# A change to a kernel

A Trainium2 kernel in raw Bass. Each change is traced through the code before it is run; then its result is given, and at the end why.

## The inputs

From the reference program:

~~~python
D_MODEL = 1024
BATCH = 1
SEQ = 256
DEPTH = 2
N_A_LAYERS = DEPTH // 2
N_B_LAYERS = DEPTH - N_A_LAYERS
LRU_WIDTH = D_MODEL
LRU_HEADS = 8
LRU_BLOCK = LRU_WIDTH // LRU_HEADS
CONV_WIDTH = 4
LRU_C = 8.0
HEAD_DIM = 64
N_HEADS = D_MODEL // HEAD_DIM
N_KV_GROUPS = 4
HEADS_PER_GROUP = N_HEADS // N_KV_GROUPS
CMP_BLOCK = 32
CMP_STRIDE = 16
CMP_HIDDEN = 256
SLC_BLOCK = 64
SLC_TOPK = 16
N_LOCAL_BLOCKS = 2
WINDOW = 512
Q_BLOCK = 128
ROPE_THETA = 10000.0
FFN_HIDDEN = ((8 * D_MODEL // 3 + 255) // 256) * 256
EPS = 1e-6
NEG = -1e30
FORCE = 1e30
HGRN_HEADS = 4
HGRN_HEAD_DIM = 128
HGRN_WIDTH = HGRN_HEADS * HGRN_HEAD_DIM
HGRN_CHUNK = 64
SB_HEADS = 8
SB_HEAD_DIM = 64
SB_WIDTH = SB_HEADS * SB_HEAD_DIM
SB_BLOCK = 128
FFN_DIM = 3584
N_EXPERTS = 8
TOP_K = 2
RMS_EPS = 1e-6
IN_WIDTH = 4 * HGRN_WIDTH + 3 * SB_WIDTH + 2 * D_MODEL
_drawn_inputs = setup_inputs
def setup_inputs(seed=0):
    out = dict(first_inputs(seed))
    for name, value in second_inputs(seed + 1).items():
        if name != "x":
            out[name + "_2"] = value
    return out
def setup_inputs(seed=0):
    import zlib
    import numpy as np
    out = dict(_drawn_inputs(seed))
    spreads = {}
    factors = {'a_norm': 3.064,
     'a_gate_b': 8.0,
     'kv_norm': 5.099,
     'k_norm': 5.017,
     'cmp_pos': 5.136,
     'cmp_b1': 6.709,
     'cmp_b2': 5.374,
     'b_norm': 6.486,
     'b_gate_b': 8.0,
     'q_norm': 6.794,
     'mix_norm_2': 5.081,
     'hgrn_lb_logits_2': 4.311,
     'hgrn_out_norm_2': 6.547,
     'ffn_norm_2': 9.887,
     'final_norm_2': 7.449}
    for name, (base, spread) in spreads.items():
        noise = np.random.default_rng([zlib.crc32(name.encode()), seed]).standard_normal(out[name].shape)
        drawn = base * np.exp(spread * noise) if base else spread * noise
        out[name] = __import__('jax').numpy.asarray(drawn.astype(out[name].dtype))
    for name, factor in factors.items():
        out[name] = (out[name] * factor).astype(out[name].dtype)
    return out
~~~

## The kernel

This version passes the check below. Parts that the changes do not touch are left out, as marked.

~~~python
from contextlib import ExitStack
import numpy as np
import concourse.bass as bass
from concourse import mybir
F32 = mybir.dt.float32
F32R = mybir.dt.float32r
I32 = mybir.dt.int32
U8 = mybir.dt.uint8
ACT = mybir.ActivationFunctionType
ALU = mybir.AluOpType
AX = mybir.AxisListType
P = 128
S = 256
M = S // P
D = 1024
KD = D // P
EPS = 1e-6
NEG = -1e30
SLOT = 4096
HD, NH, NG = 64, 16, 4
# ... lines 21 to 29 left out
FB = 512
# ... lines 31 to 33 left out
E = 8
GIVE_BANKS = [5, 6, 7, 2]
ITEMS = 12
MIN_ITEMS = 2 * S // P
NBB = F_B // FB
# ... lines 39 to 115 left out
    def take(self, eng):
        self.n += 1
        eng.wait_ge(self.filled, self.n)
        return self.banks[(self.n - 1) % len(self.banks)]
def weight_plan():
    plan, fills = {}, [0, 0, 0]
# ... lines 122 to 126 left out
        plan[key] = (s, fills[s])
# ... lines 128 to 131 left out
        plan[name] = [((nxt + kind) % 3, fills[(nxt + kind) % 3]) for kind in range(3)]
# ... lines 133 to 152 left out
    for layer in range(2):
# ... lines 154 to 164 left out
def build(nc, A, out, dbg=None):
    plan, order = weight_plan()
    ctx = ExitStack()
    with ctx:
        def sbuf(name, shape, dt=F32, stack=ctx):
            return stack.enter_context(nc.sbuf_tensor(name, shape, dt))
        def sem(name):
            return ctx.enter_context(nc.semaphore(name))
        x = sbuf("x", [P, M, D])
        xn = sbuf("xn", [P, M, D])
        with ExitStack() as st:
            uT = sbuf("uT", [P, KD, S], stack=st)
            raw = sbuf("raw", [P, 3, SLOT], stack=st)
        uh = sbuf("uh", [P, KD, S], F32R)
        raw_low = sbuf("raw_low", [P, 3, SLOT], F32R)
        const = sbuf("const", [P, CONST_F32.shape[1]])
# ... lines 181 to 186 stand in the diff
        def col(name, i=0, n=1):
            return cols[:, COL[name] + i:COL[name] + i + n]
        with ExitStack() as st:
# ... lines 190 to 198 left out
        with ExitStack() as st:
            wh = sbuf("wh", [P, 3, SLOT], F32R, stack=st)
            wl = sbuf("wl", [P, 3, SLOT], F32R, stack=st)
            with ExitStack() as inner:
                xmh = sbuf("xmh", [P, KD, P], F32R, stack=inner)
                xml = sbuf("xml", [P, KD, P], F32R, stack=inner)
                xg = sbuf("xg", [P, D], stack=inner)
# ... lines 206 to 209 left out
            hb = sbuf("hb", [P, FB], stack=st)
            hh = sbuf("hh", [P, FB], F32R, stack=st)
            hl = sbuf("hl", [P, FB], F32R, stack=st)
# ... lines 213 to 219 stand in the diff
            qn = sbuf("qn", [P, M, D], stack=st)
            tmp_a = sbuf("tmp_a", [P, D], stack=st)
            tmp_b = sbuf("tmp_b", [P, D], stack=st)
# ... lines 223 to 232 left out
            qT = sbuf("qT", [P, NH, S], stack=st)
# ... lines 234 to 269 left out
        rt = uT[:, 3:6, :].rearrange("p a b -> p (a b)")
        R_, at = {}, 0
        for name, w in [("logit", M * E), ("above", M * E * E), ("equal", M * E * E), ("rank", M * E), ("sel", 3 * E), ("pos", 3 * E),
# ... lines 273 to 279 stand in the diff
        pick, pickw = uT[:, 0:1, :].rearrange("p a (m t) -> p (a m) t", m=M), uT[:, 1:2, :].rearrange("p a (m t) -> p (a m) t", m=M)
# ... lines 281 to 288 stand in the diff
        bc_in = sem("bc_in")
        x_in = sem("x_in")
        w2_in, masks_in, wr_in, ye_in, final_in = sem("w2_in"), sem("masks_in"), sem("wr_in"), sem("ye_in"), sem("final_in")
        q_zeroed, o_filled, o_read = sem("q_zeroed"), sem("o_filled"), sem("o_read")
        kvc_out, kvc_in = sem("kvc_out"), sem("kvc_in")
        stage = sem("stage")
        dve_order, act_order = sem("dve_order"), sem("act_order")
        v_filled, v_read = sem("v_filled"), sem("v_read")
        a_filled, a_read = sem("a_filled"), sem("a_read")
        s_filled, s_read = sem("s_filled"), sem("s_read")
        norm_sq, norm_ms, norm_rt, norm_xn = sem("norm_sq"), sem("norm_ms"), sem("norm_rt"), sem("norm_xn")
# ... lines 300 to 305 left out
        first_high, first_low = sem("first_high"), sem("first_low")
# ... lines 307 to 316 left out
        sel_ready, lmax_ready, lexp_ready = sem("sel_ready"), sem("lmax_ready"), sem("lexp_ready")
        wh_full = [sem(f"wh_full{s}") for s in range(3)]
        wl_full = [sem(f"wl_full{s}") for s in range(3)]
# ... lines 320 to 329 stand in the diff
        out_ready, out_sent = sem("out_ready"), sem("out_sent")
        block = ctx.enter_context(nc.Block())
        marks = {}
        half_used = {}
        freed = {}
        class Side:
# ... lines 336 to 347 left out
            def barrier(self, name):
                self.n += 1
                marks[name] = self.n
                self.eng.drain().then_inc(stage, 1)
                self.eng.wait_ge(stage, 3 * self.n)
            def see(self, s, by=1):
                self.counts[s.name] = self.counts.get(s.name, 0) + by
                self.eng.wait_ge(s, self.counts[s.name])
            def link(self, ins, order):
                self.counts["order"] = self.counts.get("order", 0) + 1
                ins.then_inc(order, 1)
                self.eng.wait_ge(order, self.counts["order"])
# ... lines 360 to 363 left out
        def half_view(layer, q, store=raw):
# ... lines 365 to 370 left out
        MOE_B, MOE_U = 12 + NBB, 24 + 2 * NBB
# ... lines 372 to 374 left out
        def load_rows(eng, g):
            at = 0
            for name, r in ROWS[g]:
                eng.dma_start(rowbuf[at:at + r, g, :], flat_view(A[name]).rearrange("(r q) -> r q", q=P)).then_inc(rows_in[g], 16)
                at += r
        @block.tensor
        def _(pe):
# ... lines 382 to 665 left out
            def mixer(layer):
                norm(split="normalised")
                tiles = {t: ("mix_in", layer, t) for t in range(11)}
# ... lines 669 to 707 left out
                def sb_keep(h):
# ... lines 709 to 717 left out
                    mm(ps[:, b, S:S + P], ident, C("neg_not_before"), start=False, stop=True).then_inc(a_filled, 1)
# ... lines 719 to 790 left out
                for t in range(2):
                    for c in range(2):
                        half_natural(me.v, Q_OUT + 2 * t + c)
                    released(("mix_out", layer, t), me.v)
                drained(me.v)
            me.barrier("mix0")
# ... lines 797 to 803 stand in the diff
            turned = []
            for j in range(4):
                ring = (me.v, me.a)[j % 2]
# ... lines 807 to 812 left out
            pe.wait_ge(wr_in, 16)
# ... lines 814 to 823 left out
            mm(ps[:, b, 0:3 * E], C("before"), R_["sel"], start=True, stop=False)
            mm(ps[:, b, E:3 * E].rearrange("p (a e) -> p a e", e=E), C("one"), sel[:, 0:1, :].to_broadcast([P, 2, E]),
               start=False, stop=False)
            mm(ps[:, b, 2 * E:3 * E], C("one"), sel[:, 1, :], start=False, stop=True).then_inc(v_filled, 1)
# ... lines 828 to 836 stand in the diff
                    t = tr(ps[:, 5 + k // 4, (k % 4) * P:(k % 4 + 1) * P], xg[:, k * P:(k + 1) * P], ident)
                t.then_inc(picked, 1)
            def turn_weighted():
# ... lines 840 to 843 left out
            def give_back():
                pe.wait_ge(pickT_ready, 1)
                pe.wait_ge(hl_ready, MOE_U + NBB * n)
                pe.wait_ge(ye_taken, n + 1)
                pe.wait_ge(ye_half, 1)
                for m in range(M):
                    for half in range(2):
                        mm(ps[:, GIVE_BANKS[2 * m + half], :], pickT[:, m * P:(m + 1) * P],
                           ye[:, half * FB:(half + 1) * FB], start=True, stop=True).then_inc(put_done, 1)
# ... lines 853 to 859 left out
            def item(it, last=False):
                B, U = it * NBB + MOE_B, it * NBB + MOE_U
# ... lines 862 to 864 left out
                step(B + (NBB - 1), U + (NBB - 1), mid=turn_weighted if last else lambda: turn_tokens(it))
                if last:
                    turn(U + (NBB - 1), FB)
# ... lines 868 to 879 stand in the diff
            pe.wait_ge(items_ready, 1)
            n = pe.value_load(rti[0:1, 0:1], min_val=MIN_ITEMS, max_val=ITEMS)
            with pe.Fori(0, n - 1) as it:
# ... lines 883 to 885 left out
        def _(act):
# ... lines 887 to 891 left out
            def high_parts(g, off):
                for j in range(4):
                    b = me.s.take(act)
                    for kk_ in range(2):
                        k = 2 * j + kk_
                        dst = xh[:, k, :] if g != "mix_norm_2" else uh[:, k, :]
                        t = fn(dst, ps[:, b, kk_ * S:(kk_ + 1) * S], ACT.Copy, scale=col(g, off + k))
                    t.then_inc(norm_h, 1)
            def norm(g=None, ready=None):
                for m in range(M):
                    fn(xn[:, m, :], x[:, m, :], ACT.Square, accum_out=small[:, m:m + 1]).then_inc(norm_sq, 1)
                me.see(norm_ms)
                fn(small[:, 4:6], small[:, 2:4], ACT.Sqrt).then_inc(norm_rt, 1)
# ... lines 905 to 915 left out
            norm([(uT, "a_norm", 0)], ready=lambda: act.wait_ge(v_read, 1))
            me.see(lam_abs)
            fn(lam[:, 1, :], lam[:, 0, :], ACT.Exp, scale=-1.0).then_inc(lam_exp, 1)
            for f in range(KD):
# ... lines 920 to 922 left out
                act.nop().then_inc(a_read, 1)
            act.nop().then_inc(ri_ready, 1)
# ... lines 925 to 928 left out
            fn(th[:], th[:], ACT.Sqrt, scale=-1.0).then_inc(sq_ready, 1)
# ... lines 930 to 933 left out
            act.nop().then_inc(yg_ready, 1)
# ... lines 935 to 938 left out
            def high(name, kind, b, U, n):
# ... lines 940 to 942 left out
                fn(wh[:, kind, 0:n], raw[:, s, 0:n], ACT.Copy).then_inc(wh_full[kind], 1)
            def arrived_first(name, kind):
                s, f = plan[name][kind]
                act.wait_ge(slot_full[s], 16 * (f + 1))
            def silu(u, w, root=1.0):
                act.wait_ge(g_done, u + 1)
                wait(h_ready, u)
                fn(sg[:, 0:w], ps[:, 0, 0:w], ACT.Silu, scale=root).then_inc(sg_ready, 1)
            def high_h(u, w):
                act.wait_ge(t_done, u + 1)
                wait(d_done, u)
                fn(hh[:, 0:w], ps[:, 2, 0:w], ACT.Copy).then_inc(hh_ready, 1)
            def ffn(name, g, off):
# ... lines 956 to 960 left out
                fn(wh[:, 0, 0:n], raw[:, plan[name][0][0], 0:n], ACT.Copy).then_inc(first_high, 1)
                fn(wh[:, 0, n:], raw[:, plan[name][0][0], n:], ACT.Copy).then_inc(wh_full[0], 1)
                high(name, 1, 0, U0, SLOT)
                for m in range(M):
                    fn(xn[:, m, :], x[:, m, :], ACT.Square, accum_out=small[:, m:m + 1]).then_inc(norm_sq, 1)
                me.see(norm_ms)
                fn(small[:, 4:6], small[:, 2:4], ACT.Sqrt).then_inc(norm_rt, 1)
# ... lines 968 to 989 left out
            for t in range(3):
                b = me.a.take(act)
                fn(kvn[:, 1, t * 512:(t + 1) * 512], ps[:, b, :], ACT.Copy).then_inc(a_read, 1)
                if t == 0:
                    marks["kvc_a"] = me.a.n
                if t == 2:
                    act.wait_ge(a_read, me.a.n)
                    act.nop().then_inc(kvn_ready, 1)
            def root(n, rows=P):
                me.see(ms_ready)
                fn(stat[0:rows, 1, 0:n], stat[0:rows, 0, 0:n], ACT.Sqrt).then_inc(root_ready, 1)
            for _ in range(2 * M):
                root(NG)
            for t in range(2):
                b = me.a.take(act)
                fn(qn[:, 1, t * 512:(t + 1) * 512], ps[:, b, :], ACT.Copy).then_inc(a_read, 1)
            act.wait_ge(a_read, me.a.n)
            act.nop().then_inc(qn_ready, 1)
            for m in range(M):
                root(NH)
            b = me.a.take(act)
# ... lines 1011 to 1017 stand in the diff
                    c0 = NCMP + w * S + m * P
                    fn(kT[:, :, c0:c0 + P], ps[:, b, :].rearrange("p (g t) -> p g t", g=NG), ACT.Copy).then_inc(a_read, 1)
            b = me.a.take(act)
# ... lines 1021 to 1026 stand in the diff
                    for p0 in (0, HD):
                        heads = qT[p0:p0 + HD, 8 * j:8 * j + 8, m * P:(m + 1) * P].rearrange("p (c a) t -> p c a t", a=2)
                        t = fn(heads[:, :, p0 // HD, :], ps[p0:p0 + HD, b, :].rearrange("p (c t) -> p c t", c=4), ACT.Copy)
# ... lines 1030 to 1040 left out
            def turned(i, m):
                b = me.a.take(act)
                n = 2 * (m + 1) * P
                fn(pT[:, i % 2, 0:n], ps[:, b, 0:n], ACT.Copy).then_inc(a_read, 1)
                b = me.a.take(act)
                fn(pcT[0:NCMP, i % 2, :], ps[0:NCMP, b, 0:P], ACT.Copy).then_inc(a_read, 1)
# ... lines 1047 to 1054 left out
            me.barrier("ffn1")
            ffn("ffn1", "f_norm", KD)
            def mixer(layer):
                def high_half(q):
                    arrived(act, half_key(layer, q))
                    if q >= 2:
                        act.wait_ge(*half_used[layer, q - 2])
                    fn(wmh[:, q % 2], half_view(layer, q), ACT.Copy).then_inc(mh_ready, 1)
# ... lines 1063 to 1078 left out
                act.nop().then_inc(qh_ready, 1)
# ... lines 1080 to 1089 left out
                for c in range(4):
                    b = me.a.take(act)
                    fn(sqT[:, c, :], ps[:, b, 0:S], ACT.Copy, scale=HD ** -0.5).then_inc(a_read, 1)
# ... lines 1093 to 1103 left out
                for i in range(HALVES):
# ... lines 1105 to 1108 left out
                    dst, c0 = dests[j]
                    b = me.a.take(act)
                    fn(dst[:, :, c0 + c * HW:c0 + (c + 1) * HW], ps[:, b, :].rearrange("p (m n) -> p m n", m=M),
                       ACT.Copy).then_inc(a_read, 1)
# ... lines 1113 to 1125 left out
                fn(small[:, 24:32], small[:, 16:24], ACT.Sqrt).then_inc(ort_ready, 1)
                high_half(Q_OUT)
                high_half(Q_OUT + 1)
                for m in range(M):
                    b = me.a.take(act)
                    fn(oaT[:, :, m * P:(m + 1) * P], ps[:, b, :].rearrange("p (k t) -> p k t", k=4), ACT.Copy).then_inc(a_read, 1)
                for j in range(4):
                    b = me.s.take(act)
                    fn(uh[:, 2 * j:2 * j + 2, :].rearrange("p k t -> p (k t)"), ps[:, b, :], ACT.Copy).then_inc(norm_h, 1)
# ... lines 1135 to 1138 left out
            me.barrier("ffn2")
# ... lines 1140 to 1142 left out
            me.barrier("moe")
            for j in (1, 3):
                b = me.a.take(act)
                for kk_ in range(2):
# ... lines 1147 to 1167 stand in the diff
                t.then_inc(xh_ready, 1)
            def item(it, last=False):
                U = it * NBB + MOE_U
# ... lines 1171 to 1187 left out
                if last:
                    act.wait_ge(pickT_done, 1)
                    fn(pickT, ps[:, 7, 0:S], ACT.Copy).then_inc(pickT_ready, 1)
                    high_h(u, FB)
                    fn(small[:, 40:41], small[:, 2:3], ACT.Sqrt)
                    act.wait_ge(d_done, u + 1)
# ... lines 1194 to 1200 stand in the diff
            high("moe", 1, 1, MOE_U + 1, SLOT)
            act.wait_ge(items_ready, 1)
            n = act.value_load(rti[0:1, 0:1], min_val=MIN_ITEMS, max_val=ITEMS)
# ... lines 1204 to 1206 left out
            for m in range(M):
                me.see(x_final)
                fn(xn[:, 1, :], x[:, m, :], ACT.Square, accum_out=small[:, m:m + 1]).then_inc(fin_sq, 1)
                me.see(fin_ms)
                fn(small[:, 4 + m:5 + m], small[:, 2 + m:3 + m], ACT.Sqrt).then_inc(fin_rt, 1)
        @block.vector
        def _(dve):
# ... lines 1214 to 1216 left out
            def norm(g=None):
                me.norms += 1
                me.see(norm_sq, M)
                v.tensor_scalar(small[:, 2:4], small[:, 0:2], 1.0 / D, EPS, ALU.mult, ALU.add).then_inc(norm_ms, 1)
                me.see(norm_rt)
                link(v.reciprocal(small[:, 6:8], small[:, 4:6]))
                for m in range(M):
                    v.tensor_scalar(xn[:, m, :], x[:, m, :], small[:, 6 + m:7 + m], None, ALU.mult).then_inc(norm_xn, 1)
                if g is None:
                    return
                for j in (0, 2):
# ... lines 1228 to 1232 left out
                    t.then_inc(v_read, 1)
# ... lines 1234 to 1242 left out
            def residual(t, m):
                b = me.v.take(dve)
                xs = x[:, m, t * 512:(t + 1) * 512]
                v.tensor_tensor(xs, xs, ps[:, b, :], ALU.add).then_inc(v_read, 1)
            def columns(g):
                b = me.v.take(dve)
                v.tensor_copy(cols[:, g * P:g * P + ROWS_USED[g]], ps[:, b, 0:ROWS_USED[g]]).then_inc(v_read, 1)
            columns(0)
            dve.wait_ge(v_read, me.v.n)
# ... lines 1252 to 1271 left out
            for f in range(KD):
                b = me.v.take(dve)
                v.tensor_copy(zp[:, f, CONV - 1:], ps[:, b, 0:S]).then_inc(v_read, 1)
                dve.wait_ge(v_read, me.v.n)
# ... lines 1276 to 1283 left out
            v.tensor_tensor(rg[:], rg[:], lam[:, 7, :].unsqueeze(2).to_broadcast([P, KD, S]), ALU.mult).then_inc(la_ready, 1)
# ... lines 1285 to 1302 left out
            def low(name, kind, B, n):
                dve.wait_ge(wh_full[kind], B + 1)
                v.tensor_tensor(wl[:, kind, 0:n], raw[:, plan[name][kind][0], 0:n], wh[:, kind, 0:n].bitcast(F32),
                                ALU.subtract).then_inc(wl_full[kind], 1)
# ... lines 1307 to 1315 left out
            def low_h(u, w):
                dve.wait_ge(hh_ready, u + 1)
                v.tensor_tensor(hl[:, 0:w], ps[:, 2, 0:w], hh[:, 0:w].bitcast(F32), ALU.subtract).then_inc(hl_ready, 1)
# ... lines 1319 to 1324 left out
            def ffn(name, g, off):
# ... lines 1326 to 1329 left out
                v.tensor_tensor(wl[:, 0, 0:n], raw[:, plan[name][0][0], 0:n], wh[:, 0, 0:n].bitcast(F32),
                                ALU.subtract).then_inc(first_low, 1)
# ... lines 1332 to 1475 left out
            def mixer(layer):
# ... lines 1477 to 1572 left out
                def collect(j, lv):
                    if lv == 128:
                        b = me.v2.take(dve)
                        v.tensor_copy(sx[:].rearrange("p h t -> p (h t)"), ps[:, b, :]).then_inc(v_read, 1)
                        dve.wait_ge(v_read, me.v2.n)
                        return
                    mask = lmask[:, j * P:(j + 1) * P].unsqueeze(1).to_broadcast([P, 4, P])
                    for hp in range(2):
                        b = me.v2.take(dve)
                        v.copy_predicated(sd[:, 2 * hp:2 * hp + 2].rearrange("p a m t -> p (a m) t"), mask,
                                          ps[:, b, :].rearrange("p (n t) -> p n t", n=4)).then_inc(v_read, 1)
                    dve.wait_ge(v_read, me.v2.n)
                me.v2.n = me.v.n
                levels = [0] + LEVELS + [64, 128]
                def softplus(h):
# ... lines 1588 to 1593 left out
                    v.tensor_tensor(diag, diag, C("before").unsqueeze(1).to_broadcast([P, 2, P]), ALU.mult).then_inc(sp_ready, 1)
                k = 0
                low_half(8)
                for i in range(HALVES):
                    if 9 + i < Q_OUT:
                        low_half(9 + i)
                    if i in LEVEL_AT:
# ... lines 1601 to 1604 left out
                        dve.nop().then_inc(level_ready, 1)
                        k += 1
                        if k < len(levels):
                            exponents(levels[k])
                            dve.nop().then_inc(decay_ready, 1)
# ... lines 1610 to 1619 left out
                def gated_branch(dst, m, half):
                    cs = slice(half * 512, half * 512 + 512)
                    b = me.v.take(dve)
                    return v.tensor_tensor(dst[:, m, cs], ps[:, b, :], dst[:, m, cs], ALU.mult).then_inc(v_read, 1)
                me.see(gates_on)
                gated_branch(sgb, 0, 0)
                for m in range(M):
                    b = me.v.take(dve)
                    v.tensor_copy(oa[:, m, :], ps[:, b, :]).then_inc(v_read, 1)
                dve.wait_ge(v_read, me.v.n)
# ... lines 1630 to 1634 left out
                dve.nop().then_inc(oms_ready, 1)
# ... lines 1636 to 1642 left out
                v.tensor_tensor(o8, o8, small[:, 32:40].unsqueeze(2).to_broadcast([P, 8, P]), ALU.mult).then_inc(oa_ready, 1)
# ... lines 1644 to 1647 left out
                def low_sum(half):
                    for j in (2 * half, 2 * half + 1):
# ... lines 1650 to 1652 left out
                        v.tensor_tensor(two(ul), ps[:, b, :], two(uh).bitcast(F32), ALU.subtract).then_inc(s_read, 1)
                for half in range(2):
                    for m in range(M):
                        gated_branch(sga, m, half)
                        dve.wait_ge(v_read, me.v.n)
# ... lines 1658 to 1662 left out
                for q in range(4):
                    b = me.v.take(dve)
                    xs = x[:, :, q * HW:(q + 1) * HW]
                    v.tensor_tensor(xs, xs, ps[:, b, :].rearrange("p (m n) -> p m n", m=M), ALU.add).then_inc(v_read, 1)
# ... lines 1667 to 1670 left out
            me.barrier("ffn2")
# ... lines 1672 to 1674 left out
            me.barrier("moe")
            for j in (0, 2):
                b = me.v.take(dve)
                for kk_ in range(2):
# ... lines 1679 to 1687 stand in the diff
            link(v.memset(R_["sel"][:, M * E:], 0.0))
            per_m = lambda name: R_[name].rearrange("p (m e) -> p m e", m=M)
            lm = R_["logit"].rearrange("p (m e) -> p m e", m=M)
            gt8, eq8 = (R_[k].rearrange("p (m e f) -> p m e f", m=M, e=E) for k in ("above", "equal"))
# ... lines 1692 to 1696 left out
            equal = R_["equal"].rearrange("p (m n) -> p m n", m=M)
            link(v.tensor_tensor(equal, equal, C("lower_e").unsqueeze(1).to_broadcast([P, M, E * E]), ALU.mult))
            link(v.tensor_tensor(R_["above"], R_["above"], R_["equal"], ALU.add))
# ... lines 1700 to 1728 stand in the diff
            link(v.tensor_scalar(R_["more"], count, P + 0.5, None, ALU.is_gt))
            link(v.memset(R_["tiles"][:, 0:1], 1.0))
            link(v.tensor_tensor(R_["tiles"], R_["tiles"], R_["more"], ALU.add))
            link(v.tensor_tensor_scan(R_["upto"], R_["ones"], R_["tiles"], 0.0, ALU.mult, ALU.add))
            by_item = [P, ITEMS, E]
            past = R_["past"].rearrange("p (i e) -> p i e", e=E)
            v.tensor_tensor(R_["start"], R_["upto"], R_["tiles"], ALU.subtract)
            link(v.tensor_tensor(past, C("iota_i").unsqueeze(2).to_broadcast(by_item), R_["upto"].unsqueeze(1).to_broadcast(by_item),
                                 ALU.is_ge))
            link(v.tensor_reduce(R_["expert"], past, AX.X, ALU.add))
# ... lines 1739 to 1750 stand in the diff
                                 R_["start"].unsqueeze(1).to_broadcast([P, M, E]), ALU.add))
            link(v.tensor_tensor(R_["flat"], R_["flat"], R_["sel"][:, 0:M * E], ALU.mult))
            v.tensor_reduce(R_["high"], flat, AX.X, ALU.max)
            link(v.tensor_reduce(R_["both"], flat, AX.X, ALU.add))
# ... lines 1755 to 1761 stand in the diff
            v.tensor_tensor(per_m("is_high"), flat, over_e(R_["high"]), ALU.is_equal)
            link(v.tensor_reduce(R_["sum"], w, AX.X, ALU.add))
            v.tensor_scalar(R_["tail"], R_["upto"][:, E - 1:E], -float(P), float(P - 1), ALU.mult, ALU.add)
            link(v.reciprocal(R_["sum"], R_["sum"]))
            v.tensor_scalar(R_["rel"], R_["high"], R_["tail"], None, ALU.add)
            link(v.tensor_tensor(w, w, over_e(R_["sum"]), ALU.mult))
            v.tensor_scalar(R_["in_tail"], R_["rel"], -0.5, None, ALU.is_gt)
# ... lines 1769 to 1771 left out
            v.tensor_tensor(R_["step_back"], R_["rows"][:, 2:4], R_["rows"][:, 0:2], ALU.subtract)
            link(v.tensor_reduce(R_["w_low"], w, AX.X, ALU.add))
            link(v.tensor_tensor(R_["step_back"], R_["step_back"], R_["in_tail"], ALU.mult))
            v.tensor_tensor(R_["w_given"], R_["w_high"], R_["in_tail"], ALU.mult)
            link(v.tensor_tensor(R_["rows"][:, 2:4], R_["rows"][:, 2:4], R_["step_back"], ALU.subtract))
            link(v.tensor_tensor(R_["w_given"], R_["w_high"], R_["w_given"], ALU.subtract))
            def take_rows(it, halves=(0, 1)):
                dve.wait_ge(d_done, it * NBB + MOE_U + NBB)
# ... lines 1780 to 1784 left out
                    t = v.tensor_scalar(pickw[:, m, :], C("iota_slot"), R_["rel"][:, m:m + 1], R_["w_high"][:, m:m + 1],
                                        ALU.is_equal, ALU.mult)
# ... lines 1787 to 1796 left out
            def item(it, last=False):
                B, U = it * NBB + MOE_B, it * NBB + MOE_U
# ... lines 1799 to 1806 left out
                if last:
                    step(1)
                    dve.wait_ge(xg_in, n * 16)
                    v.tensor_copy(idx[:, 4:6], R_["rows"][:, 2:4]).then_inc(given_rows, 1)
# ... lines 1811 to 1815 left out
                if not last:
                    low("moe", 0, B + NBB, SLOT)
                hidden(u, FB)
                if not last:
                    low_tokens(it + 2)
# ... lines 1821 to 1828 stand in the diff
                    step(NBB, before=lambda: take_rows(it))
            low("moe", 0, MOE_B + 1, SLOT)
            hidden(MOE_U, FB)
            low("moe", 1, MOE_B + 1, SLOT)
# ... lines 1833 to 1845 left out
            for m in range(M):
                me.see(fin_sq)
                v.tensor_scalar(small[:, 2 + m:3 + m], small[:, m:m + 1], 1.0 / D, EPS, ALU.mult, ALU.add).then_inc(fin_ms, 1)
# ... lines 1849 to 1853 left out
        def _(sp_eng):
            sy = sp_eng
            sy.dma_start(x[:], A["x"].rearrange("a (m p) d -> p (a m) d", p=P)).then_inc(x_in, 16)
            sy.dma_start(const[:], A["const_f32"]).then_inc(const_in, 16)
# ... lines 1858 to 1861 left out
            def fill(s, src, k, w, free=None):
                if free or held[s]:
                    sy.wait_ge(*(free or held[s]))
                sy.dma_start(raw[:, s, 0:k * w].rearrange("p (k n) -> p k n", k=k), src).then_inc(slot_full[s], 16)
# ... lines 1866 to 1890 left out
                        ffn_tiles("ffn2", A["dense_w_gate_2"][0], A["dense_w_up_2"][0], A["dense_w_down_2"][0])
# ... lines 1892 to 1929 left out
            def one(kind, w, e, B, cs):
                src = w[bass.ds(e, 1), :, cs, :] if kind == 2 else w[bass.ds(e, 1), :, :, cs]
                sy.wait_ge(wl_full[kind], B)
# ... lines 1933 to 1940 left out
            def item(it, last=False):
                B = it * NBB + MOE_B
# ... lines 1943 to 1964 left out
        def _(po):
            load_rows(po, 1)
            for name, (at, w) in BC.items():
                po.dma_start(bc[:, at:at + w], flat_view(A[name]).partition_broadcast(P)).then_inc(bc_in, 16)
            po.wait_ge(stage, 3 * marks["nsa"])
# ... lines 1970 to 1975 stand in the diff
            po.wait_ge(kvc_out, 16)
            for kv in range(2):
                for g in range(NG):
                    r = (kv * NG + g) * NCMP
                    for half in range(2):
# ... lines 1981 to 1994 stand in the diff
                nc.gpsimd.memset(sd[:], 0.0).then_inc(pool_set, 1)
                po.wait_ge(pool_set, 3 * layer + 2)
# ... lines 1997 to 2023 stand in the diff
_INS = ["x", "a_norm", "a_w_in", "a_conv_w", "a_conv_b", "a_gate_w", "a_gate_b", "a_lambda", "a_w_out", "kv_norm",
        "kv_w", "k_norm", "cmp_pos", "cmp_w1", "cmp_b1", "cmp_w2", "cmp_b2", "b_norm", "b_w_in", "b_gate_b", "q_norm",
        "b_w_out", "f_norm", "f_w_in", "f_w_out", "mix_norm_2", "w_in_2", "hgrn_lb_logits_2", "hgrn_out_norm_2",
        "w_branch_hgrn_2", "w_branch_sb_2", "w_out_2", "ffn_norm_2", "dense_w_gate_2", "dense_w_up_2",
# ... lines 2028 to 2040 left out
~~~

## The check

Each version is built for the chip and then run in the instruction-level simulator with its race detector on. The run must end, and the outputs must be finite and agree with the reference within bounds. A version can fail by a data race, a semaphore race, a deadlock, NaN or inf, wrong values, a read of memory that it has not written, or a refusal by the build. The simulator fills memory that was never written with NaN and refuses most reads of bytes that still belong to an earlier tile.

## Change 1, to the kernel above

~~~diff
--- before.py
+++ after.py
@@ -181,6 +181,7 @@
         cols = sbuf("cols", [P, 2 * P])
         bc = sbuf("bc", [P, BC_W])
         small = sbuf("small", [P, 64])
+        wr = bc[:, 0:KD * E]
         def C(name, rows=P):
             a, w = CONSTS[name]
             return const[0:rows, a:a + w]
@@ -213,7 +214,6 @@
             ye = sbuf("ye", [P, D], stack=st)
             rti = sbuf("rti", [1, 16], I32, stack=st)
             idx = sbuf("idx", [P, 6], I32, stack=st)
-            wr = sbuf("wr", [P, KD * E], stack=st)
         with ExitStack() as st:
             ubT = sbuf("ubT", [P, KD, S], stack=st)
             kvn = sbuf("kvn", [P, M, 6 * NG * HD], stack=st)
@@ -273,7 +273,7 @@
                         ("tiles", E), ("more", E), ("ones", E), ("upto", E), ("start", E), ("past", ITEMS * E), ("expert", ITEMS),
                         ("flat", M * E), ("high", M), ("both", M), ("rows", 4), ("scaled", M * E), ("neg_max", M), ("exp", M * E),
                         ("weight", M * E), ("sum", M), ("is_high", M * E), ("w_low", M), ("w_high", M), ("tail", 1), ("rel", M),
-                        ("in_tail", M), ("w_given", M), ("step_back", M)]:
+                        ("in_tail", M), ("w_given", M), ("step_back", M), ("root_of", M)]:
             R_[name] = rt[:, at:at + w]
             at += w
         sel = R_["sel"].rearrange("p (m e) -> p m e", e=E)
@@ -281,8 +281,7 @@
         pickT = uT[:, 2, :]
         ps = ctx.enter_context(nc.psum_tensor("ps", [P, 8, 512], F32))
         kv_scratch = nc.dram_tensor("kv_scratch", [S, 512], F32, kind="Internal").ap()
-        xg_rows = nc.dram_tensor("xg_rows", [(ITEMS + 1) * P, D], F32, kind="Internal").ap()
-        ye_rows = nc.dram_tensor("ye_rows", [ITEMS * P, D], F32, kind="Internal").ap()
+        item_rows = nc.dram_tensor("item_rows", [(ITEMS + 1) * P, D], F32, kind="Internal").ap()
         slot_full = [sem(f"slot_full{s}") for s in range(3)]
         const_in = sem("const_in")
         rows_in = [sem(f"rows_in{i}") for i in range(2)]
@@ -320,10 +319,10 @@
         g_done, u_done, t_done, d_done = sem("g_done"), sem("u_done"), sem("t_done"), sem("d_done")
         sg_ready, h_ready, hh_ready, hl_ready, d_added = (
             sem("sg_ready"), sem("h_ready"), sem("hh_ready"), sem("hl_ready"), sem("d_added"))
-        pick_ready, picked, xh_ready, xl_ready = sem("pick_ready"), sem("picked"), sem("xh_ready"), sem("xl_ready")
+        pick_ready, picked, xh_ready, xl_ready, xh_first = sem("pick_ready"), sem("picked"), sem("xh_ready"), sem("xl_ready"), sem("xh_first")
         pickw_ready, pickT_done, pickT_ready, put_done = sem("pickw_ready"), sem("pickT_done"), sem("pickT_ready"), sem("put_done")
         items_ready, rows_known, rows_gone, xg_in = sem("items_ready"), sem("rows_known"), sem("rows_gone"), sem("xg_in")
-        zeroed, zero_sent = sem("zeroed"), sem("zero_sent")
+        zero_sent = sem("zero_sent")
         ye_taken, ye_half, ye_out = sem("ye_taken"), sem("ye_half"), sem("ye_out")
         given_rows, rows_back, rows_added, x_final = sem("given_rows"), sem("rows_back"), sem("rows_added"), sem("x_final")
         fin_sq, fin_ms, fin_rt = sem("fin_sq"), sem("fin_ms"), sem("fin_rt")
@@ -797,7 +796,6 @@
             mixer(0)
             me.barrier("ffn2")
             ffn("ffn2")
-            pe.wait_ge(zero_sent, 32)
             me.barrier("mix1")
             mixer(1)
             me.barrier("moe")
@@ -828,9 +826,10 @@
             def gather():
                 for k in range(KD):
                     o = ps[:, 5 + k // 4, (k % 4) * P:(k % 4 + 1) * P]
-                    mm(o, xn[:, 0, k * P:(k + 1) * P], pick[:, 0, :], start=True, stop=False)
-                    t = mm(o, xn[:, 1, k * P:(k + 1) * P], pick[:, 1, :], start=False, stop=True)
-                t.then_inc(picked, 1)
+                    mm(o, x[:, 0, k * P:(k + 1) * P], pick[:, 0, :], start=True, stop=False)
+                    t = mm(o, x[:, 1, k * P:(k + 1) * P], pick[:, 1, :], start=False, stop=True)
+                    if k % 4 == 3:
+                        t.then_inc(picked, 1)
             def turn_tokens(it):
                 pe.wait_ge(xg_in, 16 * it + 16)
                 for k in range(KD):
@@ -868,12 +867,12 @@
                     down(B + (NBB - 1), U + (NBB - 1), FB, begin=False)
                     give_back()
                 else:
-                    pe.wait_ge(xh_ready, it + 2)
+                    pe.wait_ge(xh_ready, it + 1)
                     pe.wait_ge(xl_ready, it + 2)
                     step(B + NBB, U + NBB, end=True)
             pe.wait_ge(pick_ready, 1)
             gather()
-            pe.wait_ge(xh_ready, 1)
+            pe.wait_ge(xh_first, 2)
             pe.wait_ge(xl_ready, 1)
             gate_up(0, MOE_B, MOE_U, 0, FB, parts=True, hi=xmh, lo=xml)
             gate_up(1, MOE_B, MOE_U, 0, FB, hi=xmh, lo=xml)
@@ -1011,7 +1010,6 @@
             fn(hidden_n, ps[0:NG * NCMP, b, :], ACT.Copy).then_inc(a_read, 1)
             me.see(gate_ready)
             fn(gate[:], gate[:], ACT.Sigmoid).then_inc(gated, 1)
-            act.wait_ge(q_zeroed, 1)
             for m in range(M):
                 for w in range(2):
                     b = me.a.take(act)
@@ -1021,6 +1019,7 @@
             for j in range(4):
                 t = fn(h1T[:, j, 0:NG * NCMP], ps[:, b, j * 64:j * 64 + NG * NCMP], ACT.Gelu_apprx_tanh, bias=col("cmp_b1", j))
             t.then_inc(a_read, 1)
+            act.wait_ge(zero_sent, 16)
             for m in range(M):
                 for j in range(2):
                     b = me.a.take(act)
@@ -1147,21 +1146,26 @@
                     k = 2 * j + kk_
                     t = fn(uT[:, k, :], ps[:, b, kk_ * S:(kk_ + 1) * S], ACT.Copy, scale=col("ffn_norm_2", KD + k))
                 t.then_inc(a_read, 1)
-            arrived_first("moe", 0)
-            nh = SLOT // 2
-            fn(wh[:, 0, 0:nh], raw[:, plan["moe"][0][0], 0:nh], ACT.Copy).then_inc(first_high, 1)
             for m in range(M):
                 fn(xg[:] if m else gb[:], x[:, m, :], ACT.Square, accum_out=small[:, m:m + 1]).then_inc(norm_sq, 1)
             me.see(norm_ms)
             fn(small[:, 4:6], small[:, 2:4], ACT.Sqrt).then_inc(norm_rt, 1)
+            arrived_first("moe", 0)
+            nh = SLOT // 2
+            fn(wh[:, 0, 0:nh], raw[:, plan["moe"][0][0], 0:nh], ACT.Copy).then_inc(first_high, 1)
             fn(wh[:, 0, nh:], raw[:, plan["moe"][0][0], nh:], ACT.Copy).then_inc(wh_full[0], 1)
+            for j in range(2):
+                act.wait_ge(picked, j + 1)
+                for k in range(4 * j, 4 * j + 4):
+                    t = fn(xmh[:, k, :], ps[:, 5 + j, (k % 4) * P:(k % 4 + 1) * P], ACT.Copy, scale=col("ffn_norm_2", KD + k))
+                t.then_inc(xh_first, 1)
             high("moe", 1, 0, MOE_U, SLOT)
             me.see(lmax_ready)
             for m in range(M):
                 t = fn(R_["exp"][:, m * E:(m + 1) * E], R_["scaled"][:, m * E:(m + 1) * E], ACT.Exp, bias=R_["neg_max"][:, m:m + 1])
             t.then_inc(lexp_ready, 1)
             def take_tokens(count, u):
-                act.wait_ge(picked, count)
+                act.wait_ge(picked, count + 1)
                 act.wait_ge(u_done, u)
                 for j in range(2):
                     t = fn(xmh[:, 4 * j:4 * j + 4, :], ps[:, 5 + j, :].rearrange("p (k t) -> p k t", k=4), ACT.Copy)
@@ -1194,7 +1198,6 @@
                     fn(ye[:, FB:], ps[:, 4, :], ACT.Copy).then_inc(ye_half, 1)
                 else:
                     step(NBB)
-            take_tokens(1, MOE_U)
             high("moe", 2, 0, MOE_U, SLOT)
             silu(MOE_U, FB)
             high("moe", 0, 1, MOE_U + 1, SLOT)
@@ -1679,9 +1682,11 @@
                     k = 2 * j + kk_
                     t = v.tensor_scalar(uT[:, k, :], ps[:, b, kk_ * S:(kk_ + 1) * S], col("ffn_norm_2", KD + k), None, ALU.mult)
                 t.then_inc(v_read, 1)
-            me.see(first_high)
-            nh, g0 = SLOT // 2, plan["moe"][0][0]
-            v.tensor_tensor(wl[:, 0, 0:nh], raw[:, g0, 0:nh], wh[:, 0, 0:nh].bitcast(F32), ALU.subtract).then_inc(first_low, 1)
+            me.norms += 1
+            me.see(norm_sq, M)
+            v.tensor_scalar(small[:, 2:4], small[:, 0:2], 1.0 / D, EPS, ALU.mult, ALU.add).then_inc(norm_ms, 1)
+            me.see(norm_rt)
+            link(v.reciprocal(small[:, 6:8], small[:, 4:6]))
             b = me.v.take(dve)
             v.tensor_copy(R_["logit"], ps[:, b, 0:M * E]).then_inc(v_read, 1)
             dve.wait_ge(v_read, me.v.n)
@@ -1700,29 +1705,35 @@
             link(v.tensor_reduce(R_["rank"], R_["above"].rearrange("p (n f) -> p n f", f=E), AX.X, ALU.add))
             link(v.tensor_scalar(R_["sel"][:, 0:M * E], R_["rank"], 1.5, None, ALU.is_lt))
             dve.nop().then_inc(sel_ready, 1)
-            me.norms += 1
-            me.see(norm_sq, M)
-            v.tensor_scalar(small[:, 2:4], small[:, 0:2], 1.0 / D, EPS, ALU.mult, ALU.add).then_inc(norm_ms, 1)
-            me.see(norm_rt)
-            link(v.reciprocal(small[:, 6:8], small[:, 4:6]))
+            over_e = lambda a: a.unsqueeze(2).to_broadcast([P, M, E])
+            link(v.tensor_tensor(R_["root_of"], sel[:, 0:M, 0], small[:, 6:8], ALU.mult))
+            me.see(first_high)
+            nh, g0 = SLOT // 2, plan["moe"][0][0]
+            v.tensor_tensor(wl[:, 0, 0:nh], raw[:, g0, 0:nh], wh[:, 0, 0:nh].bitcast(F32), ALU.subtract).then_inc(first_low, 1)
+            b = me.v.take(dve)
+            v.tensor_copy(R_["pos"], ps[:, b, 0:3 * E]).then_inc(v_read, 1)
+            dve.wait_ge(v_read, me.v.n)
+            for m in range(M):
+                t = v.tensor_scalar(pick[:, m, :], C("iota_slot"), R_["pos"][:, m * E:m * E + 1], R_["root_of"][:, m:m + 1],
+                                    ALU.is_equal, ALU.mult)
+            t.then_inc(pick_ready, 1)
+            dve.wait_ge(wh_full[0], MOE_B + 1)
+            v.tensor_tensor(wl[:, 0, nh:], raw[:, g0, nh:], wh[:, 0, nh:].bitcast(F32), ALU.subtract).then_inc(wl_full[0], 1)
+            for j in range(2):
+                dve.wait_ge(xh_first, j + 1)
+                for k in range(4 * j, 4 * j + 4):
+                    t = v.scalar_tensor_tensor(xml[:, k, :], ps[:, 5 + j, (k % 4) * P:(k % 4 + 1) * P], col("ffn_norm_2", KD + k),
+                                               xmh[:, k, :].bitcast(F32), ALU.mult, ALU.subtract)
+            t.then_inc(xl_ready, 1)
+            low("moe", 1, MOE_B, SLOT)
+            link(v.tensor_tensor(per_m("scaled"), lm, over_e(small[:, 6:8]), ALU.mult))
+            link(v.tensor_reduce(R_["neg_max"], per_m("scaled"), AX.X, ALU.max))
+            link(v.tensor_scalar(R_["neg_max"], R_["neg_max"], -1.0, None, ALU.mult))
+            dve.nop().then_inc(lmax_ready, 1)
             dve.wait_ge(ye_in, 16)
             for m in range(M):
                 t = v.scalar_tensor_tensor(xn[:, m, :], x[:, m, :], small[:, 6 + m:7 + m], ye[:], ALU.mult, ALU.mult)
             t.then_inc(ye_taken, 1)
-            b = me.v.take(dve)
-            v.tensor_copy(R_["pos"], ps[:, b, 0:3 * E]).then_inc(v_read, 1)
-            dve.wait_ge(v_read, me.v.n)
-            for m in range(M):
-                t = v.tensor_scalar(pick[:, m, :], C("iota_slot"), R_["pos"][:, m * E:m * E + 1], sel[:, m, 0:1],
-                                    ALU.is_equal, ALU.mult)
-            t.then_inc(pick_ready, 1)
-            over_e = lambda a: a.unsqueeze(2).to_broadcast([P, M, E])
-            link(v.tensor_tensor(per_m("scaled"), lm, over_e(small[:, 6:8]), ALU.mult))
-            link(v.tensor_reduce(R_["neg_max"], per_m("scaled"), AX.X, ALU.max))
-            link(v.tensor_scalar(R_["neg_max"], R_["neg_max"], -1.0, None, ALU.mult))
-            dve.nop().then_inc(lmax_ready, 1)
-            dve.wait_ge(wh_full[0], MOE_B + 1)
-            v.tensor_tensor(wl[:, 0, nh:], raw[:, g0, nh:], wh[:, 0, nh:].bitcast(F32), ALU.subtract).then_inc(wl_full[0], 1)
             count = R_["pos"][:, 2 * E:3 * E]
             v.memset(R_["ones"], 1.0)
             v.tensor_scalar(R_["tiles"], count, 0.5, None, ALU.is_gt)
@@ -1739,12 +1750,11 @@
             v.tensor_copy(rti[0:1, 0:1], R_["upto"][0:1, E - 1:E])
             v.tensor_copy(rti[0:1, 1:1 + ITEMS], R_["expert"][0:1, :]).then_inc(items_ready, 1)
             def low_tokens(count):
-                dve.wait_ge(xh_ready, count)
+                dve.wait_ge(xh_ready, count - 1)
                 for j in range(2):
                     t = v.tensor_tensor(xml[:, 4 * j:4 * j + 4, :], ps[:, 5 + j, :].rearrange("p (k t) -> p k t", k=4),
                                         xmh[:, 4 * j:4 * j + 4, :].bitcast(F32), ALU.subtract)
                 t.then_inc(xl_ready, 1)
-            low_tokens(1)
             flat = per_m("flat")
             link(v.tensor_scalar(R_["start"], R_["start"], float(P), 1.0, ALU.mult, ALU.add))
             link(v.tensor_tensor(flat, R_["pos"][:, 0:M * E].rearrange("p (m e) -> p m e", m=M),
@@ -1755,7 +1765,6 @@
             v.tensor_scalar(R_["rows"][:, 2:4], R_["high"], -1.0, None, ALU.add)
             link(v.scalar_tensor_tensor(R_["rows"][:, 0:2], R_["both"], -1.0, R_["high"], ALU.add, ALU.subtract))
             v.tensor_copy(idx[:, 0:4], R_["rows"]).then_inc(rows_known, 1)
-            low("moe", 1, MOE_B, SLOT)
             me.see(lexp_ready)
             w = per_m("weight")
             link(v.tensor_tensor(R_["weight"], R_["exp"], R_["sel"][:, 0:M * E], ALU.mult))
@@ -1821,8 +1830,8 @@
                     low("moe", 1, B + NBB, SLOT)
                 low("moe", 2, B + (NBB - 1), SLOT)
                 if last:
+                    low_h(u, FB)
                     add_rows(0)
-                    low_h(u, FB)
                     add_rows(1)
                     take_rows(it, (0,))
                 else:
@@ -1970,6 +1979,9 @@
             po.dma_start(w2[:].rearrange("p k c d -> p (k c) d"),
                          A["cmp_w2"].rearrange("k (c p) d -> p (k c) d", p=P)).then_inc(w2_in, 16)
             nc.gpsimd.memset(qT[:], 0.0).then_inc(q_zeroed, 1)
+            po.wait_ge(q_zeroed, 1)
+            zeros = qT[:, 0:D // S, :].rearrange("p h t -> p (h t)").unsqueeze(1).to_broadcast([P, ITEMS + 1, D])
+            po.dma_start(item_rows.rearrange("(i p) d -> p i d", p=P), zeros).then_inc(zero_sent, 16)
             po.wait_ge(v_read, marks["kvc_v"])
             po.wait_ge(a_read, marks["kvc_a"])
             po.dma_start(kv_scratch.rearrange("(m p) n -> p m n", p=P), kvn[:, :, 0:512]).then_inc(kvc_out, 16)
@@ -1981,14 +1993,10 @@
                         src = kv_scratch[half * CS:half * CS + NCMP * CS, kv * 256 + g * HD:kv * 256 + g * HD + HD]
                         po.dma_start(xc[r:r + NCMP, half * CS * HD:(half + 1) * CS * HD].rearrange(
                             "c (l d) -> c l d", d=HD), src.rearrange("(c l) d -> c l d", l=CS)).then_inc(kvc_in, 16)
+            po.wait_ge(stage, 3 * marks["ffn1"])
+            po.dma_start(wr.rearrange("p (k e) -> p k e", e=E),
+                         A["moe_router_2"][0].rearrange("(k p) e -> p k e", p=P)).then_inc(wr_in, 16)
             for layer in range(2):
-                if layer:
-                    po.wait_ge(stage, 3 * marks["ffn2"])
-                    nc.gpsimd.memset(ye[:], 0.0).then_inc(zeroed, 1)
-                    po.wait_ge(zeroed, 1)
-                    for rows, tiles in ((xg_rows, ITEMS + 1), (ye_rows, ITEMS)):
-                        po.dma_start(rows.rearrange("(i p) d -> p i d", p=P),
-                                     ye[:].unsqueeze(1).to_broadcast([P, tiles, D])).then_inc(zero_sent, 16)
                 po.wait_ge(stage, 3 * marks[f"mix{layer}"])
                 po.dma_start(t3[:].rearrange("p h t -> p (h t)"), A["const_masks"]).then_inc(masks_in, 16)
                 nc.gpsimd.memset(keep[:], 1.0).then_inc(pool_set, 1)
@@ -1997,27 +2005,25 @@
                 nc.gpsimd.memset(keep[:].rearrange("p h (c s) -> p (h c) s", s=HC)[:, :, 0:1], 0.0).then_inc(pool_set, 1)
             po.wait_ge(stage, 3 * marks["moe"])
             po.dma_start(ye[:], A["ffn_norm_2"][1, :].partition_broadcast(P)).then_inc(ye_in, 16)
-            po.dma_start(wr[:].rearrange("p (k e) -> p k e", e=E),
-                         A["moe_router_2"][0].rearrange("(k p) e -> p k e", p=P)).then_inc(wr_in, 16)
             po.wait_ge(rows_known, 1)
             for c in range(4):
-                po.indirect_dma_start(xg_rows, bass.IndirectOffsetOnAxis(ap=idx[:, c:c + 1], axis=0), xn[:, c % 2, :], None,
+                po.indirect_dma_start(item_rows, bass.IndirectOffsetOnAxis(ap=idx[:, c:c + 1], axis=0), xn[:, c % 2, :], None,
                                       bounds_check=ITEMS * P - 1, oob_is_err=False).then_inc(rows_gone, 16)
             po.wait_ge(items_ready, 1)
             n = po.value_load(rti[0:1, 0:1], min_val=MIN_ITEMS, max_val=ITEMS)
             po.wait_ge(rows_gone, 64)
             def rows_of(t, it):
                 return t[bass.ds(it * P, P), :]
-            po.dma_start(xg[:], xg_rows[P:2 * P, :]).then_inc(xg_in, 16)
+            po.dma_start(xg[:], item_rows[P:2 * P, :]).then_inc(xg_in, 16)
             with po.Fori(1, n) as it:
                 po.wait_ge(ye_taken, it + 1)
-                po.dma_start(rows_of(ye_rows, it - 1), ye[:]).then_inc(ye_out, 16)
+                po.dma_start(rows_of(item_rows, it - 1), ye[:]).then_inc(ye_out, 16)
                 po.wait_ge(ye_out, it * 16)
-                po.wait_ge(picked, it + 1)
-                po.dma_start(xg[:], rows_of(xg_rows, it + 1)).then_inc(xg_in, 16)
+                po.wait_ge(picked, it + 2)
+                po.dma_start(xg[:], rows_of(item_rows, it + 1)).then_inc(xg_in, 16)
             po.wait_ge(given_rows, 1)
             for c, dst in ((0, gb[:]), (1, xn[:, 0, :]), (4, xg[:]), (5, xn[:, 1, :])):
-                po.indirect_dma_start(dst, None, ye_rows, bass.IndirectOffsetOnAxis(ap=idx[:, c:c + 1], axis=0),
+                po.indirect_dma_start(dst, None, item_rows, bass.IndirectOffsetOnAxis(ap=idx[:, c:c + 1], axis=0),
                                       bounds_check=ITEMS * P - 1, oob_is_err=False).then_inc(rows_back, 16)
             po.wait_ge(rows_added, 2)
             po.dma_start(xn[:, 0, :], A["final_norm_2"].partition_broadcast(P)).then_inc(final_in, 16)
~~~

### Trace

1. The diff, in order.
 - `wr` becomes `bc[:, 0:KD * E]`, 64 columns; its own tile goes.
 - `root_of`, M wide, joins the R_ table in `uT[:, 3:6]`.
 - `xg_rows` and `ye_rows` merge into `item_rows`, 13 tiles of 128 rows.
 - `xh_first` is added and `zeroed` dropped; PE loses `zero_sent >= 32`.
 - `gather` reads `x` and increments `picked` twice; PE wait counts move.
 - ACT's `q_zeroed` wait becomes `zero_sent >= 16`, just before the qT writes.
 - ACT runs the norm first, then fills `xmh` from banks 5 and 6; `take_tokens(1, MOE_U)` goes.
 - DVE reorders the norm, `root_of`, `pick`, the `xml` parts, `low("moe", 1)`, `scaled` and `xn`.
 - DVE's last item runs `low_h` before `add_rows(0)`.
 - Pool zeroes `item_rows` from qT, loads `wr` after the ffn1 barrier, and uses `item_rows` with `picked >= it + 2`.

2. R_ space. First line: 16+128+128+16+24+24 = 336. From `tiles` to `expert`: 5·8+96+12 = 148, giving 484. From `flat` to `exp`: 16+2+2+4+16+2+16 = 58, giving 542. From `weight` to `rel`: 41, giving 583. The last four names add 8, giving 591, below the 768 columns of `rt`.

3. Who writes `root_of` before its read? `link(v.tensor_tensor(R_["root_of"], sel[:, 0:M, 0], small[:, 6:8], ALU.mult))` comes after the linked `sel` and the linked reciprocal. `sel[:, 0:M, 0]` is [P, 2] with step 8, and `small[:, 6:8]` is [P, 2]. `link` waits for completion, which the Trainium skill requires for a value used as the next Vector operation's pointer scalar. The two pointer scalars of `pick` are both fp32.

4. Arithmetic of item 0. Before: `xn` = x·root·gain, picked by 0/1. Now: x times (is_equal·sel·root), then the gain by `scale=col("ffn_norm_2", KD + k)`. After the gather, partitions are features, so a per-feature column is the right scalar. An unselected token has root_of 0. `xml` is ps·gain minus `xmh`, with one PSUM tensor input and one SBUF input, which the skill permits. The product is the same up to fp32 rounding.

5. `picked`, by trips. The gather gives 1 at k=3 (bank 5 whole) and 2 at k=7. ACT waits 1 and then 2. `turn_tokens(0)` gives 3, and `turn_tokens(it)` gives it+3. `take_tokens(count)` waits count+1; the call in `item` is left out, but the matching `low_tokens(it + 2)` is printed, so the count is it+3. Pool at it=1 waits 3, which is `turn_tokens(0)`; at it=n-1 it waits n+1, which is `turn_tokens(n-2)`. Consistent.

6. `xh_ready` now starts at item 0's `take_tokens`, value 1. PE waits it+1 and DVE waits count-1 = it+1. `xl_ready` still gets its first increment from the `xml` block, so it+2 stands.

7. Banks 5 and 6. While ACT reads bank 5, PE writes bank 6: different banks. DVE reads bank 5 after `xh_first >= 1`, while ACT reads bank 6: different again. Can PE's next write to 5 and 6 meet a late DVE read? PE waits `xl_ready >= 1`, incremented by the last `xml` instruction, before `gate_up`. Closed.
 Did the removed `act.wait_ge(u_done, u)` protect `xmh`? All earlier units end before the "moe" barrier, and the first writes come after it.

8. Is there a cycle at the start of moe? ACT: copies of uT, Square, `norm_ms`, Sqrt, `first_high`, `wh_full[0]`, then `picked`. DVE: `norm_sq`, `norm_rt`, logits, `sel_ready`, `first_high`, pos, `pick_ready`, `wh_full[0]`, `xh_first`, `low("moe", 1)`. PE: logits, `sel_ready`, pos, `pick_ready`, gather. `low("moe", 1)` needs ACT's `high("moe", 1)`, which follows ACT's `xh_first`. `lmax_ready` follows, and ACT waits for it after that. `ye_in` needs only the "moe" stage. No cycle; the interior waits of `high` are left out.
 DVE's norm, moved ahead of the logits, writes only `small`, so it does not touch uT while PE reads it.

9. The merged DRAM rows. Tile r (r ≥ 1) is read into `xg` by the DMA issued before the loop for r=1 or at it=r-1. It is overwritten with `ye` at it=r+1. At it=r Pool has waited `picked >= r+2`, reached by `turn_tokens(r-1)`, which waits `xg_in >= 16r`, that very read. So the read is complete. Tile 0 is never read as input; its first `ye` write comes after `rows_gone >= 64`. The highest read is it+1 = n ≤ 12, inside 13 tiles.

10. Could the final gather read token rows in place of results? Tile n-1 is never written with `ye`. `step_back` replaces a high row in the tail by the low row, and its `w_given` is zero. A low row belongs to an earlier expert than the high one, while the last tile belongs to the last expert holding tokens, so low rows avoid that tile. Every other tile is sent, and `ye_out >= it * 16` is waited in each trip.

11. The zeros. Pool memsets qT, waits `q_zeroed`, and broadcasts `qT[:, 0:4, :]`, 1024 floats, to 13 tiles. ACT waits `zero_sent >= 16` before the heads writes, which the skill counts as full landing. Pool issues this before its `v_read` and `a_read` waits, so it does not hang on ACT. kT writes now precede the wait, but the memset does not touch kT. Later scatters follow ACT's wait through the "moe" stage.

12. `wr` in `bc`. The load waits `3 * marks["ffn1"]`, so all three engines have drained the NSA phase. PE's `wr_in >= 16` is kept. Which vector lies in the first 64 columns, and whether the mixers read it, is left out. The load is placed after NSA on purpose, but no printed line settles it.

13. The scatter of `xn`. DVE writes it before `rows_known`, in stream order with linked steps and waits between, and `ye` arrives by `ye_in`. PE's `gather` no longer reads `xn`.
 `low_h` before `add_rows(0)`: `hl_ready` rises earlier. `give_back` writes bank 2 only after `hl_ready`, and bank 7 after `pickT_ready`. The body of `add_rows` is left out; its gathered sources are SBUF tiles.

14. Weighing. No printed line yields a fault. The riskiest new access is the `ye` write into `item_rows` over rows still to be fetched; `po.wait_ge(picked, it + 2)` closes it. The remaining risk is the unseen content of `bc[:, 0:64]`, which would show as wrong values. The forecast is a pass.

Verdict before the run: it passes the check (chance of passing: 80 in 100).

### Result

The version passed the check. It also gave the right result on a Trainium2 chip.

## Why change 1 passed

A near version failed with a data race:

~~~text
PsumBankConflict: PSUM bank conflict (core 0): Activation READ(ps) and the earlier PE WRITE(ps) both use PSUM bank 5, partitions 0-31, and nothing orders them: the earlier instruction is PE instruction #6725 and engine Activation is only synchronized with PE instructions through #6719.
Prior Instruction I-6240 :  PE Matmult out=[dt.float32@ps_set+2944:[[4096, 128], [1, 128]]] in=[dt.float32@uT_set+128:[[2048, 128], [1, 128]], dt.float32@x_set+1408:[[2048, 128], [1, 128]]] start_tensor_calc=False stop_tensor_calc=True tile_size=(128, 128) tile_position=(0, 0)  update:S[picked]++1
[cut]
~~~

From that version to this one (the hunks that bear on the fault; 3 others are left out):

~~~diff
--- before.py
+++ after.py
@@ -828,5 +828,7 @@
                     o = ps[:, 5 + k // 4, (k % 4) * P:(k % 4 + 1) * P]
                     mm(o, x[:, 0, k * P:(k + 1) * P], pick[:, 0, :], start=True, stop=False)
-                    mm(o, x[:, 1, k * P:(k + 1) * P], pick[:, 1, :], start=False, stop=True).then_inc(picked, 1)
+                    t = mm(o, x[:, 1, k * P:(k + 1) * P], pick[:, 1, :], start=False, stop=True)
+                    if k % 4 == 3:
+                        t.then_inc(picked, 1)
             def turn_tokens(it):
                 pe.wait_ge(xg_in, 16 * it + 16)
@@ -1153,8 +1155,9 @@
             fn(wh[:, 0, 0:nh], raw[:, plan["moe"][0][0], 0:nh], ACT.Copy).then_inc(first_high, 1)
             fn(wh[:, 0, nh:], raw[:, plan["moe"][0][0], nh:], ACT.Copy).then_inc(wh_full[0], 1)
-            for k in range(KD):
-                act.wait_ge(picked, k + 1)
-                fn(xmh[:, k, :], ps[:, 5 + k // 4, (k % 4) * P:(k % 4 + 1) * P], ACT.Copy,
-                   scale=col("ffn_norm_2", KD + k)).then_inc(xh_first, 1)
+            for j in range(2):
+                act.wait_ge(picked, j + 1)
+                for k in range(4 * j, 4 * j + 4):
+                    t = fn(xmh[:, k, :], ps[:, 5 + j, (k % 4) * P:(k % 4 + 1) * P], ACT.Copy, scale=col("ffn_norm_2", KD + k))
+                t.then_inc(xh_first, 1)
             high("moe", 1, 0, MOE_U, SLOT)
             me.see(lmax_ready)
@@ -1717,8 +1720,9 @@
             dve.wait_ge(wh_full[0], MOE_B + 1)
             v.tensor_tensor(wl[:, 0, nh:], raw[:, g0, nh:], wh[:, 0, nh:].bitcast(F32), ALU.subtract).then_inc(wl_full[0], 1)
-            for k in range(KD):
-                dve.wait_ge(xh_first, k + 1)
-                t = v.scalar_tensor_tensor(xml[:, k, :], ps[:, 5 + k // 4, (k % 4) * P:(k % 4 + 1) * P], col("ffn_norm_2", KD + k),
-                                           xmh[:, k, :].bitcast(F32), ALU.mult, ALU.subtract)
+            for j in range(2):
+                dve.wait_ge(xh_first, j + 1)
+                for k in range(4 * j, 4 * j + 4):
+                    t = v.scalar_tensor_tensor(xml[:, k, :], ps[:, 5 + j, (k % 4) * P:(k % 4 + 1) * P], col("ffn_norm_2", KD + k),
+                                               xmh[:, k, :].bitcast(F32), ALU.mult, ALU.subtract)
             t.then_inc(xl_ready, 1)
             low("moe", 1, MOE_B, SLOT)
~~~

The easiest place to break was the early evacuation of the gather from banks 5 and 6. PE still writes while ACT and DVE already read. The line that keeps it right is `if k % 4 == 3:` over `t.then_inc(picked, 1)`: `picked` reaches 1 only when bank 5 holds all four blocks, and 2 when bank 6 does. ACT's `act.wait_ge(picked, j + 1)` therefore opens a bank that PE has finished writing. DVE follows on `xh_first`, raised after ACT's last read of that bank.

The near version incremented `picked` on every k and let ACT read block k after `act.wait_ge(picked, k + 1)`. Nothing then ordered ACT's read of one block of bank 5 against PE's write of a later one. The message shows this: ACT's read and PE instruction #6725 share bank 5, with ACT synchronized only through #6719, and the printed matmul carries `S[picked]++1`. The columns were disjoint, but the PSUM page's rule is by bank and 32-partition quadrant, not by address. The per-block `xh_first` also let DVE read a bank that ACT was still reading, a likely second conflict that the cut message does not show.

The trace in hindsight. The forecast was right. Step 7 decided it, with step 5's count: `picked` 1 at k=3 and 2 at k=7 puts each reader on a finished bank. Step 7's "while ACT reads bank 5, PE writes bank 6" is the condition the near version broke.

Step 5 rested on a guess at the left-out `take_tokens` call; step 8 left the interior waits of `high` open; step 13 left the body of `add_rows` open. Step 12 left open which vector occupies `bc[:, 0:64]` and whether the mixers read it; the pass shows that overwriting it does no harm for the checked inputs, though not which vector it is. The reported chip result agrees.

To carry over. When a change lets a second engine drain a matmul result in parts, check that each semaphore increment comes only after the last write to the PSUM bank and quadrant that the reader opens, or that PE waits for the reader before it writes there again, since disjoint columns of one bank and quadrant still collide.
